# Width of the padded convolution row `u` in the short-conv mixer

A Trainium2 kernel in Tile, reviewed for correctness before it was run.

## The reference

~~~python
import jax, jax.numpy as jnp
from jax import lax
import numpy as np
D_MODEL = 1024
BATCH = 1
SEQ = 1024
DEPTH = 1
DEC_BATCH = 1
DEC_SEQ = 256
PAST_LEN = 128
N_MIXERS = 2
CONV_WIDTH = 3
MLSTM_HEADS = 8
QK_DIM = D_MODEL // (2 * MLSTM_HEADS)
V_DIM = D_MODEL // MLSTM_HEADS
QK_W = MLSTM_HEADS * QK_DIM
MLSTM_PROJ = 2 * QK_W + 2 * D_MODEL + 4 * MLSTM_HEADS
CHUNK = 128
D_FF = -(-8 * D_MODEL // (3 * 256)) * 256
EPS = 1e-6
kernel_name = "hybrid_conv_mlstm_bidir_encoder"
def rms_norm(x, g):
    xf = x.astype(jnp.float32)
    y = xf * lax.rsqrt(jnp.mean(xf * xf, axis=-1, keepdims=True) + EPS)
    return (y * g.astype(jnp.float32)).astype(x.dtype)
def short_conv_mixer(x, w_in, conv_w, w_out):
    S = x.shape[1]
    b, c, v = jnp.split(x @ w_in, 3, axis=-1)
    u = c * v
    pad = CONV_WIDTH // 2
    up = jnp.pad(u, ((0, 0), (pad, pad), (0, 0)))
    conv = sum(up[:, j:j + S] * conv_w[j] for j in range(CONV_WIDTH))
    return (b * conv) @ w_out
def mlstm_chunkwise(q, k, v, log_i, log_f):
    Bn, H, S, dk = q.shape
    dv = v.shape[-1]
    nc = S // CHUNK
    def to_chunks(a):
        return jnp.moveaxis(a.reshape((Bn, H, nc, CHUNK) + a.shape[3:]), 2, 0)
    xs = tuple(map(to_chunks, (q, k, v, log_i, log_f)))
    lower = jnp.tril(jnp.ones((CHUNK, CHUNK), dtype=bool))
    def step(carry, xs_c):
        C, n, m = carry
        qb, kb, vb, ib, fb = xs_c
        bcum = jnp.cumsum(fb, axis=-1)
        dmat = bcum[..., :, None] - bcum[..., None, :] + ib[..., None, :]
        dmat = jnp.where(lower, dmat, -jnp.inf)
        m_inter = bcum + m[..., None]
        m_t = jnp.maximum(m_inter, jnp.max(dmat, axis=-1))
        w_intra = jnp.exp(dmat - m_t[..., None])
        w_inter = jnp.exp(m_inter - m_t)
        scores = jnp.einsum('bhtd,bhsd->bhts', qb, kb) * w_intra
        num = (jnp.einsum('bhts,bhsv->bhtv', scores, vb)
               + w_inter[..., None] * jnp.einsum('bhtd,bhdv->bhtv', qb, C))
        den = jnp.sum(scores, axis=-1) + w_inter * jnp.einsum('bhtd,bhd->bht', qb, n)
        h = num / jnp.maximum(jnp.abs(den), jnp.exp(-m_t))[..., None]
        b_last = bcum[..., -1]
        d_last = b_last[..., None] - bcum + ib
        m_new = jnp.maximum(b_last + m, jnp.max(d_last, axis=-1))
        w_s = jnp.exp(d_last - m_new[..., None])
        decay = jnp.exp(b_last + m - m_new)
        C_new = decay[..., None, None] * C + jnp.einsum('bhs,bhsd,bhsv->bhdv', w_s, kb, vb)
        n_new = decay[..., None] * n + jnp.einsum('bhs,bhsd->bhd', w_s, kb)
        return (C_new, n_new, m_new), h
    init = (jnp.zeros((Bn, H, dk, dv), jnp.float32),
            jnp.zeros((Bn, H, dk), jnp.float32),
            jnp.zeros((Bn, H), jnp.float32))
    _, hs = lax.scan(step, init, xs)
    return jnp.moveaxis(hs, 0, 2).reshape(Bn, H, S, dv)
def mlstm_mixer(x, w_in, b_gate, norm_g, w_out):
    Bn, S, _ = x.shape
    H = MLSTM_HEADS
    proj = x @ w_in
    q, k, v, o, gates = jnp.split(
        proj, [QK_W, 2 * QK_W, 2 * QK_W + D_MODEL, 2 * QK_W + 2 * D_MODEL], axis=-1)
    def heads(a, d):
        return a.reshape(Bn, S, H, d).transpose(0, 2, 1, 3).astype(jnp.float32)
    qh = heads(q, QK_DIM) * (QK_DIM ** -0.5)
    kh = heads(k, QK_DIM)
    vh = heads(v, V_DIM)
    g = (gates.astype(jnp.float32) + b_gate.astype(jnp.float32)).transpose(0, 2, 1)
    i_f, f_f, i_b, f_b = jnp.split(g, 4, axis=1)
    h_fwd = mlstm_chunkwise(qh, kh, vh, i_f, jax.nn.log_sigmoid(f_f))
    flip = lambda a: jnp.flip(a, axis=2)
    h_bwd = flip(mlstm_chunkwise(flip(qh), flip(kh), flip(vh), flip(i_b),
                                 flip(jax.nn.log_sigmoid(f_b))))
    h = h_fwd + h_bwd
    h = h * lax.rsqrt(jnp.mean(h * h, axis=-1, keepdims=True) + EPS)
    h = h.transpose(0, 2, 1, 3).reshape(Bn, S, D_MODEL) * norm_g.astype(jnp.float32)
    h = (jax.nn.sigmoid(o.astype(jnp.float32)) * h).astype(x.dtype)
    return h @ w_out
def swiglu(x, w_in, w_out):
    gate, up = jnp.split(x @ w_in, 2, axis=-1)
    return (jax.nn.silu(gate) * up) @ w_out
def trunk(x, norms, conv_w_in, conv_w, conv_w_out,
          mlstm_w_in, mlstm_b_gate, mlstm_norm, mlstm_w_out, ffn_w_in, ffn_w_out):
    for i in range(DEPTH):
        j = i // N_MIXERS
        h = rms_norm(x, norms[i, 0])
        if i % N_MIXERS == 0:
            mix = short_conv_mixer(h, conv_w_in[j], conv_w[j], conv_w_out[j])
        else:
            mix = mlstm_mixer(h, mlstm_w_in[j], mlstm_b_gate[j], mlstm_norm[j], mlstm_w_out[j])
        x = x + rms_norm(mix, norms[i, 1])
        h = rms_norm(x, norms[i, 2])
        x = x + rms_norm(swiglu(h, ffn_w_in[i], ffn_w_out[i]), norms[i, 3])
    return x
def setup_inputs(seed: int = 0) -> dict:
    key = jax.random.key(seed)
    ks = jax.random.split(key, 16)
    n_conv = (DEPTH + N_MIXERS - 1) // N_MIXERS
    n_ml = DEPTH // N_MIXERS
    H = MLSTM_HEADS
    nrm = lambda k, s, scale: jax.random.normal(k, s, jnp.float32) * scale
    gb = jax.random.normal(ks[7], (n_ml, 4 * H), jnp.float32)
    gate_offset = jnp.concatenate([jnp.zeros((H,)), 3.0 * jnp.ones((H,)),
                                   jnp.zeros((H,)), 3.0 * jnp.ones((H,))]).astype(jnp.float32)
    return {
        "x_prompt": nrm(ks[0], (BATCH, SEQ, D_MODEL), 1.0),
        "x_sample": nrm(ks[1], (DEC_BATCH, DEC_SEQ, D_MODEL), 1.0),
        "norms": 1.0 + nrm(ks[2], (DEPTH, 4, D_MODEL), 0.05),
        "conv_w_in": nrm(ks[3], (n_conv, D_MODEL, 3 * D_MODEL), D_MODEL ** -0.5),
        "conv_w": nrm(ks[4], (n_conv, CONV_WIDTH, D_MODEL), CONV_WIDTH ** -0.5),
        "conv_w_out": nrm(ks[5], (n_conv, D_MODEL, D_MODEL), D_MODEL ** -0.5),
        "mlstm_w_in": nrm(ks[6], (n_ml, D_MODEL, MLSTM_PROJ), D_MODEL ** -0.5),
        "mlstm_b_gate": gate_offset + 0.3 * gb,
        "mlstm_norm": 1.0 + nrm(ks[8], (n_ml, D_MODEL), 0.05),
        "mlstm_w_out": nrm(ks[9], (n_ml, D_MODEL, D_MODEL), D_MODEL ** -0.5),
        "ffn_w_in": nrm(ks[10], (DEPTH, D_MODEL, 2 * D_FF), D_MODEL ** -0.5),
        "ffn_w_out": nrm(ks[11], (DEPTH, D_FF, D_MODEL), D_FF ** -0.5),
    }
def reference(x_prompt, x_sample, norms, conv_w_in, conv_w, conv_w_out,
              mlstm_w_in, mlstm_b_gate, mlstm_norm, mlstm_w_out, ffn_w_in, ffn_w_out):
    y_prompt = trunk(x_prompt, norms, conv_w_in, conv_w, conv_w_out,
                     mlstm_w_in, mlstm_b_gate, mlstm_norm, mlstm_w_out, ffn_w_in, ffn_w_out)
    y_sample = trunk(x_sample, norms, conv_w_in, conv_w, conv_w_out,
                     mlstm_w_in, mlstm_b_gate, mlstm_norm, mlstm_w_out, ffn_w_in, ffn_w_out)
    return (y_prompt, y_sample)
_drawn_inputs = setup_inputs
def setup_inputs(seed=0):
    import zlib
    import numpy as np
    out = dict(_drawn_inputs(seed))
    spreads = {}
    factors = {}
    for name, (base, spread) in spreads.items():
        noise = np.random.default_rng([zlib.crc32(name.encode()), seed]).standard_normal(out[name].shape)
        drawn = base * np.exp(spread * noise) if base else spread * noise
        out[name] = __import__('jax').numpy.asarray(drawn.astype(out[name].dtype))
    for name, factor in factors.items():
        out[name] = (out[name] * factor).astype(out[name].dtype)
    return out
~~~

## The kernel before

This version passed the check below.

~~~python
from contextlib import ExitStack
import concourse.bass as bass
import concourse.tile as tile
from concourse import mybir
from concourse._compat import with_exitstack
from concourse.masks import make_identity
F32 = mybir.dt.float32
F32R = mybir.dt.float32r
BF16 = mybir.dt.bfloat16
AF = mybir.ActivationFunctionType
ALU = mybir.AluOpType
P = 128
D = 1024
KD = D // P
KH = KD // 2
H = D // 2
SEQ_P, SEQ_S = 1024, 256
T = SEQ_P + SEQ_S
NT = T // P
F = 2816
KF = F // P
KP = KF // 2
EPS = 1e-6
CH = [(0, 512), (512, 512), (1024, 256)]
UNITS = [(0, 4), (1, 5), (2, 6), (3, 7), (8, 9)]
HALF = len(UNITS) * P
GROUPS = [[0]] + [[j, j + 1] for j in range(1, KP, 2)]
SLOTS = 23
@with_exitstack
def encoder_kernel(ctx: ExitStack, tc: tile.TileContext, xT, x, g0T, gB, cwT, w1, w2, w3, w4, out_p, out_s):
    nc = tc.nc
    PS = bass.MemoryType.PSUM
    const = ctx.enter_context(tc.tile_pool(name="const", bufs=1))
    tmp = ctx.enter_context(tc.tile_pool(name="tmp", bufs=3))
    mem = ctx.enter_context(tc.tile_pool(name="mem", bufs=1))
    ps = ctx.enter_context(tc.tile_pool(name="ps", bufs=8, space=PS))
    dram = ctx.enter_context(tc.tile_pool(name="dram", bufs=1, space=bass.MemoryType.DRAM))
    free = {
        "b": [f"b{i}" for i in range(SLOTS)],
        "a": [f"a{i}" for i in range(3)],
        "s": [f"s{i}" for i in range(2)],
    }
    held = {}
    def get(name, shape, dt=F32, kind="b"):
        if kind == "as":
            kind = "s" if free["s"] else "a"
        tag = free[kind].pop(0)
        t = mem.tile([P, *shape], dt, tag=tag, name=name)
        held[id(t)] = (t, tag)
        return t
    def put(*tiles):
        for t in tiles:
            tag = held.pop(id(t))[1]
            free[tag[0]].append(tag)
    nhalf = const.tile([P, 4], F32, tag="nhalf", name="nhalf")
    nc.vector.memset(nhalf, -0.5)
    g0 = const.tile([P, KD], F32, tag="g0", name="g0")
    nc.scalar.dma_start(g0, g0T)
    warm = const.tile([P, 4], F32, tag="warm", name="warm")
    nc.scalar.activation(warm, nhalf, AF.Copy)
    cw = const.tile([P, 3, KD], F32, tag="cw", name="cw")
    ident = const.tile([P, P], F32, tag="ident", name="ident")
    make_identity(nc, ident)
    x1d = dram.tile([NT, P, D], F32, tag="x1d", name="x1d")
    actd = dram.tile([len(UNITS), KP, P, 14 * P], F32, tag="actd", name="actd")
    def f32(ap):
        return ap.bitcast(F32)
    def split(hi, lo, src):
        nc.scalar.activation(hi, src, AF.Copy)
        nc.vector.tensor_tensor(out=lo, in0=src, in1=f32(hi), op=ALU.subtract)
    def sub(out, a, b):
        nc.vector.tensor_tensor(out=out, in0=a, in1=b, op=ALU.subtract)
    def add(out, a, b):
        return nc.vector.tensor_tensor(out=out, in0=a, in1=b, op=ALU.add)
    def mul(out, a, b):
        nc.vector.tensor_tensor(out=out, in0=a, in1=b, op=ALU.mult)
    def copy(out, a):
        nc.scalar.activation(out, a, AF.Copy)
    def new_ps(name):
        return ps.tile([P, 512], F32, tag="mm", name=name)
    def new_tmp(name):
        return tmp.tile([P, 512], F32, tag="ta", name=name, bufs=6)
    def rstd(dst, sums, n, pin=lambda ins: ins):
        pin(nc.vector.tensor_scalar(out=dst, in0=sums, scalar1=1.0 / D, scalar2=EPS, op0=ALU.mult, op1=ALU.add))
        nc.gpsimd.tensor_tensor(out=dst, in0=dst, in1=nhalf[:, :n], op=ALU.pow)
    def small(n, name, dt=F32):
        return tmp.tile([P, 4], dt, tag="small", name=name, bufs=8)[:, :n]
    def sumsq(parts, name, pin=lambda ins: ins):
        acc = small(2, name)
        for h, src in enumerate(parts):
            junk = new_tmp(f"j_{name}_{h}")
            nc.scalar.activation(junk, src, AF.Square, accum_out=acc[:, h : h + 1])
        tot = small(1, name + "t")
        pin(nc.vector.tensor_tensor(out=tot, in0=acc[:, 0:1], in1=acc[:, 1:2], op=ALU.add))
        rstd(tot, tot, 1, pin)
        return tot
    def halves(ap):
        return [ap[:, :H], ap[:, H:]]
    class Feat:
        def __init__(self, name, dt=F32, kinds=None):
            self.t = {(kh, c): get(f"{name}{kh}{c}", [KH, 512], dt) for kh in (0, 1) for c in (0, 1)}
            self.t[2] = get(f"{name}2", [KD, 256], dt)
        def ap(self, c, k):
            return self.t[2][:, k] if c == 2 else self.t[k // KH, c][:, k % KH]
        def tiles(self, i):
            if i >= 8:
                return [(0, KD, self.t[2][:, :, (i - 8) * P : (i - 7) * P])]
            t0 = i % 4 * P
            return [(kh * KH, KH, self.t[kh, i // 4][:, :, t0 : t0 + P]) for kh in (0, 1)]
        def put(self):
            put(*self.t.values())
    TERMS = ((0, 0), (0, 1), (1, 0))
    xf = Feat("x")
    hf = [Feat("hh", F32R), Feat("hl", F32R)]
    ones = const.tile([P, P], F32R, tag="ones", name="ones")
    nc.scalar.activation(ones, ident, AF.Copy, scale=0.0, bias=1.0)
    UW = T + 4
    u = get("u", [UW], kind="a")
    for col in (0, SEQ_P + 1, SEQ_P + 2, UW - 1):
        nc.vector.memset(u[:, col : col + 1], 0.0)
    r1 = get("r1", [T], kind="a")
    r2 = get("r2", [T], kind="a")
    def u_off(t):
        return 1 + t if t < SEQ_P else 3 + t
    idle = new_tmp("idle")
    nc.vector.memset(idle, 0.0)
    warmup = new_ps("warmup")
    for j in range(2):
        nc.tensor.matmul(warmup, idle[:, :P], idle, start=j == 0, stop=j == 1)
    def load_x(c, k0, k1):
        t0, n = CH[c]
        src = xT[k0:k1, :, t0 : t0 + n].rearrange("k p t -> p k t")
        dst = xf.t[2] if c == 2 else xf.t[k0 // KH, c]
        nc.sync.dma_start(dst if c == 2 else dst[:, k0 % KH : (k1 - 1) % KH + 1], src)
    stage = [get(f"stage{i}", [KH, 3 * P]) for i in (0, 1)]
    wd = w1.rearrange("(s d) p (k c) -> d k p s c", s=3, k=KD)
    for k in range(KD):
        load_x(0, k, k + 1)
        nc.sync.dma_start(stage[k // KH][:, k % KH].rearrange("p (s c) -> p s c", s=3), wd[0, k])
    nc.sync.dma_start(cw, cwT)
    def split_x(c, ks=range(KD)):
        for k in ks:
            s = g0[:, k : k + 1]
            nc.scalar.activation(hf[0].ap(c, k), xf.ap(c, k), AF.Copy, scale=s)
            nc.vector.scalar_tensor_tensor(
                out=hf[1].ap(c, k), in0=xf.ap(c, k), scalar=s, in1=f32(hf[0].ap(c, k)),
                op0=ALU.mult, op1=ALU.subtract,
            )
    rx = {}
    def sumsq_x(c):
        n = CH[c][1]
        rx[c] = small(n // P, f"rx{c}")
        for i2 in range(n // P // 2):
            rows = get(f"rows{c}_{i2}", [2, D])
            for h in range(2):
                i = 2 * i2 + h
                nc.sync.dma_start(rows[:, h], x[CH[c][0] // P + i])
                nc.scalar.activation(rows[:, h], rows[:, h], AF.Square, accum_out=rx[c][:, i : i + 1])
            put(rows)
    def stats(c):
        t0, n = CH[c]
        rstd(rx[c], rx[c], n // P)
        r = [small(n // P, f"r{p}{c}", F32R) for p in "hl"]
        split(*r, rx[c])
        bc = new_ps(f"bc{c}")
        dg = get(f"dg{c}", [2, n], F32R)
        for j in range(2):
            for i in range(n // P):
                nc.vector.tensor_scalar(
                    out=dg[:, j, i * P : (i + 1) * P], in0=ident, scalar1=f32(r[j][:, i : i + 1]),
                    scalar2=None, op0=ALU.mult,
                )
            nc.tensor.matmul(bc[:, :n], ones, dg[:, j], start=j == 0, stop=j == 1)
        put(dg)
        copy(r1[:, t0 : t0 + n], bc[:, :n])
        nc.scalar.activation(r2[:, t0 : t0 + n], bc[:, :n], AF.Square)
    pt, tb, cs = {}, {}, {}
    wt, raw = {}, {}
    ORDER = [("w1", s * KD + d) for d in range(KD) for s in (1, 2, 0)] + [("w2", k) for k in range(KD)]
    N1 = 3 * KD
    srcs = {"w1": w1, "w2": w2}
    def load_w(n):
        if n < len(ORDER) and n not in raw and n not in wt:
            kind, a = ORDER[n]
            raw[n] = get(f"{kind}r{n}", [D], kind="s")
            nc.sync.dma_start(raw[n], srcs[kind][a])
    def ensure_w(n):
        if n < len(ORDER) and n not in wt:
            load_w(n)
            wt[n] = get(f"{ORDER[n][0]}s{n}", [2, D], F32R)
            split(wt[n][:, 0], wt[n][:, 1], raw[n])
            put(raw.pop(n))
            load_w(n + 1)
    def mm1(n, chunks):
        s, d = (1, 2, 0)[n % 3], n // 3
        for c in chunks:
            pt[s, c] = new_ps(f"p{s}{d}_{c}")
        for k in range(KD):
            sl = slice(k * P, (k + 1) * P)
            for j, (w, part) in enumerate(TERMS):
                for c in chunks:
                    nc.tensor.matmul(
                        pt[s, c][:, : CH[c][1]], wt[n][:, w, sl], hf[part].ap(c, k),
                        start=k == 0 and j == 0, stop=k == KD - 1 and j == 2,
                    )
    def evac_c(d, c):
        t0, n = CH[c]
        cs[c] = new_tmp(f"cs{d}_{c}")
        mul(cs[c][:, :n], pt[1, c][:, :n], r2[:, t0 : t0 + n])
    def evac_v(d, c):
        t0, n = CH[c]
        uo = u_off(t0)
        mul(u[:, uo : uo + n], cs[c][:, :n], pt[2, c][:, :n])
    def conv(d, c):
        t0, n = CH[c]
        uo = u_off(t0) - 1
        tb[c] = new_tmp(f"tb{d}_{c}")
        t = tb[c][:, :n]
        nc.scalar.activation(t, u[:, uo : uo + n], AF.Copy, scale=cw[:, 0, d : d + 1])
        for j in (1, 2):
            nc.vector.scalar_tensor_tensor(
                out=t, in0=u[:, uo + j : uo + j + n], scalar=cw[:, j, d : d + 1], in1=t,
                op0=ALU.mult, op1=ALU.add,
            )
        mul(t, t, r1[:, t0 : t0 + n])
    def evac_b(d, c):
        n = CH[c][1]
        mul(zf.ap(c, d), tb[c][:, :n], pt[0, c][:, :n])
    for s in (1, 2, 0):
        pt[s, 0] = new_ps(f"p{s}0_0")
    for i in range(3):
        wt[i] = get(f"w1s{i}", [2, D], F32R)
    for k in range(KD):
        split_x(0, [k])
        for i in range(3):
            sl = slice(k * P, (k + 1) * P)
            src = (1, 2, 0)[i] * P
            split(wt[i][:, 0, sl], wt[i][:, 1, sl], stage[k // KH][:, k % KH, src : src + P])
        for i, s in enumerate((1, 2, 0)):
            sl = slice(k * P, (k + 1) * P)
            for j, (w, part) in enumerate(TERMS):
                nc.tensor.matmul(
                    pt[s, 0], wt[i][:, w, sl], hf[part].ap(0, k),
                    start=k == 0 and j == 0, stop=k == KD - 1 and j == 2,
                )
    put(*stage)
    load_x(1, 0, 4)
    load_x(1, 4, 8)
    split_x(1)
    sumsq_x(0)
    load_x(2, 0, 8)
    mm1(0, [1])
    split_x(2)
    xf.put()
    zf = Feat("z")
    mm1(1, [1])
    stats(0)
    evac_c(0, 0)
    evac_v(0, 0)
    sumsq_x(1)
    mm1(2, [1])
    sumsq_x(2)
    mm1(0, [2])
    mm1(1, [2])
    stats(1)
    evac_c(0, 1)
    evac_v(0, 1)
    conv(0, 0)
    evac_b(0, 0)
    put(wt.pop(0), wt.pop(1))
    ensure_w(3)
    mm1(2, [2])
    put(wt.pop(2))
    stats(2)
    evac_c(0, 2)
    evac_v(0, 2)
    ensure_w(4)
    for c in (1, 2):
        conv(0, c)
        evac_b(0, c)
    for n in range(3, N1):
        s, d = (1, 2, 0)[n % 3], n // 3
        ensure_w(n + 2)
        mm1(n, range(3))
        put(wt.pop(n))
        for c in range(3):
            {1: evac_c, 2: evac_v, 0: evac_b}[s](d, c)
        if s == 2:
            for c in range(3):
                conv(d, c)
    put(u, r1, r2)
    hf[0].put()
    hf[1].put()
    for k in range(KD):
        ensure_w(N1 + k)
    w2t = [wt.pop(N1 + k) for k in range(KD)]
    gb = get("gb", [2, D])
    for i in (0, 1):
        nc.sync.dma_start(gb[:, i], gB[i].partition_broadcast(P))
    ar = {(kh, c): get(f"ar{kh}{c}", [KH, 512]) for kh in (0, 1) for c in (0, 1)}
    hs = [get(f"hs{p}", [KD, 256], F32R) for p in "hl"]
    hts, mx, zs = {}, {}, {}
    def transposes(i):
        for q in range(2):
            o = new_ps(f"tr{i}_{q}")
            for k in range(4):
                nc.tensor.transpose(
                    o[:, k * P : (k + 1) * P], hts[i][:, (4 * q + k) * P : (4 * q + k + 1) * P], ident
                )
            ov = o.rearrange("p (k t) -> p k t", k=4)
            if i < 8:
                t0 = i % 4 * P
                dst = ar[q, i // 4][:, :, t0 : t0 + P]
                if q:
                    nc.vector.tensor_copy(dst, ov)
                else:
                    copy(dst, ov)
            else:
                t0 = (i - 8) * P
                split(*(h[:, 4 * q : 4 * q + 4, t0 : t0 + P] for h in hs), ov)
        put(hts.pop(i))
    def split_z(i):
        zs[i] = get(f"zs{i}", [2, KD, P], F32R)
        for k0, n, src in zf.tiles(i):
            split(zs[i][:, 0, k0 : k0 + n], zs[i][:, 1, k0 : k0 + n], src)
    def mm2(*tiles, ks=range(KD)):
        for i in tiles:
            if i not in mx:
                mx[i] = [new_ps(f"mx{i}_{h}") for h in range(2)]
        for k in ks:
            for i in tiles:
                for j, (w, part) in enumerate(TERMS):
                    for h in range(2):
                        nc.tensor.matmul(
                            mx[i][h], zs[i][:, part, k], w2t[k][:, w, h * H : (h + 1) * H],
                            start=k == 0 and j == 0, stop=k == KD - 1 and j == 2,
                        )
    def after_mm2(i):
        put(zs.pop(i))
        xt = xts.pop(i)
        o = mx.pop(i)
        r = sumsq(o, f"n1_{i}")
        x1 = get(f"x1_{i}", [D], kind="a")
        for h in range(2):
            sl = slice(h * H, (h + 1) * H)
            nc.vector.scalar_tensor_tensor(
                out=x1[:, sl], in0=o[h], scalar=r, in1=gb[:, 0, sl], op0=ALU.mult, op1=ALU.mult
            )
        add(x1, x1, xt)
        put(xt)
        nc.sync.dma_start(x1d[i], x1)
        r = sumsq(halves(x1), f"n2_{i}")
        hts[i] = get(f"ht{i}", [D], kind="s")
        nc.vector.scalar_tensor_tensor(out=hts[i], in0=x1, scalar=r, in1=gb[:, 1], op0=ALU.mult, op1=ALU.mult)
        put(x1)
    ORDER2 = [i for uu in UNITS for i in uu]
    xts = {}
    def load_xt(i):
        xts[i] = get(f"xt{i}", [D], kind="a")
        nc.sync.dma_start(xts[i], x[i])
    raw3, t3 = {}, {}
    def load_w3(f):
        if f < KF:
            raw3[f] = get(f"w3r{f}", [4, 512])
            nc.sync.dma_start(raw3[f][:, 0:4:3], w3[f].rearrange("p (b c) -> p b c", b=2))
            nc.sync.dma_start(raw3[f][:, 1:3], w3[KF + f].rearrange("p (b c) -> p b c", b=2))
    def sums(rw, part=(0, 1)):
        if 0 in part:
            sub(rw[:, 0], rw[:, 1], rw[:, 0])
            sub(rw[:, 1], rw[:, 2], rw[:, 1])
        if 1 in part:
            sub(rw[:, 2], rw[:, 2], rw[:, 0])
            sub(rw[:, 3], rw[:, 3], rw[:, 2])
    def make(f, what):
        if f >= KF:
            return
        if what == "sums":
            sums(raw3[f])
            return
        blocks = {"g": slice(0, 4, 3), "u": slice(1, 3), "t13": slice(0, 2), "t24": slice(2, 4)}[what]
        t = t3[what, f] = get(f"w3{what}{f}", [2, 2, 512], F32R)
        split(t[:, 0], t[:, 1], raw3[f][:, blocks])
        sums_made[f] = sums_made.get(f, 0) + what.startswith("t")
        if sums_made[f] == 2:
            put(raw3.pop(f))
    sums_made = {}
    cb = {}
    def make_c(name, src):
        cb[name] = [get(f"{name}{p}", [KH, 512], F32R) for p in "hl"]
        for k in (0, 2):
            split(cb[name][0][:, k : k + 2], cb[name][1][:, k : k + 2], src[:, k : k + 2])
    def product(out, stat, mov, first, last, n=512):
        for k in range(KH):
            for j, (w, part) in enumerate(TERMS):
                nc.tensor.matmul(
                    out[:, :n], stat(w, k), mov(part, k),
                    start=first and k == 0 and j == 0, stop=last and k == KH - 1 and j == 2,
                    skip_group_check=not first and n == 512,
                )
    load_xt(ORDER2[0])
    load_xt(ORDER2[1])
    split_z(ORDER2[0])
    split_z(ORDER2[1])
    for n, i in enumerate(ORDER2):
        last = n == NT - 1
        if n == 0:
            mm2(i, ORDER2[1])
        elif n > 1:
            mm2(i, ks=range(KH))
            if last:
                put(*w2t[:KH])
            transposes(ORDER2[n - 2])
            mm2(i, ks=range(KH, KD))
        if last:
            put(*w2t[KH:])
        after_mm2(i)
        if n and not last:
            split_z(ORDER2[n + 1])
            load_xt(ORDER2[n + 1])
        if n == 6:
            put(*(zf.t[kh, c] for kh in (0, 1) for c in (0, 1)))
            load_w3(0)
            for what in ("g", "u", "sums"):
                make(0, what)
        if n == 8:
            put(zf.t[2])
            make_c("a11", ar[0, 0])
    a11, a12, a21, a22 = ar[0, 0], ar[1, 0], ar[0, 1], ar[1, 1]
    make_c("a12", a12)
    add(a21, a21, a22)
    sub(a11, a21, a11)
    make(0, "t24")
    make_c("s2", a11)
    s3 = get("s3", [KH, 512])
    nc.gpsimd.tensor_tensor(out=s3, in0=a22, in1=a11, op=ALU.subtract)
    make(0, "t13")
    make_c("s1", a21)
    put(a21)
    make_c("s3", s3)
    put(s3)
    nc.gpsimd.tensor_tensor(out=a12, in0=a12, in1=a11, op=ALU.subtract)
    put(a11)
    A11, A12, S1, S2, S3, S4, A22 = range(7)
    act = {}
    act_left = set(range(KP))
    def spill(j):
        a, b = act.pop(2 * j), act.pop(2 * j + 1)
        a11, a21, a12, a22 = a[:, 0], a[:, 1], b[:, 0], b[:, 1]
        def part(c, src):
            st = get(f"st{j}_{c}", [2, HALF], F32R, kind="as" if j == KP - 1 else "s")
            split(st[:, 0], st[:, 1], src)
            for p in range(2):
                nc.sync.dma_start(
                    actd[:, j, :, (2 * c + p) * P : (2 * c + p + 1) * P].rearrange("u p t -> p u t"),
                    f32(st[:, p]).rearrange("p (u t) -> p u t", t=P),
                )
            put(st)
        part(A11, a11)
        yield
        part(A12, a12)
        yield
        part(A22, a22)
        yield
        add(a21, a21, a22)
        yield
        part(S1, a21)
        yield
        sub(a11, a21, a11)
        yield
        part(S2, a11)
        yield
        sub(a22, a22, a11)
        yield
        part(S3, a22)
        yield
        sub(a12, a12, a11)
        yield
        part(S4, a12)
        put(a, b)
        act_left.discard(j)
    def ffn_in(f):
        def W(what, b):
            return lambda w, k: t3[what, f][:, w, b, k * P : (k + 1) * P]
        def C(name):
            return lambda part, k: cb[name][part][:, k]
        def S(k0):
            return lambda part, k: hs[part][:, k0 + k]
        def done(what, *names):
            if what:
                put(t3.pop((what, f)))
            if final:
                for name in names:
                    put(*cb.pop(name))
                while not {0, 1} <= set(made) and step():
                    pass
        late, final = f == 0, f == KF - 1
        X, Y, Z = (new_ps(f"{q}{f}") for q in "xyz")
        SG, SU = (new_ps(f"{q}{f}") for q in ("sg", "su"))
        c11, c12, c22, g2 = (new_tmp(f"{q}{f}") for q in ("c11_", "c12_", "c22_", "g2_"))
        a = get(f"act{f}", [2, HALF], kind="a")
        act[f] = a
        product(X, W("g", 0), C("a11"), True, True)
        copy(c11, X)
        if not late:
            product(SG, W("g", 0), S(0), True, False, 256)
        done(None, "a11")
        product(Y, W("g", 1), C("a12"), True, True)
        add(c11, c11, Y)
        nc.scalar.activation(c11, c11, AF.Silu)
        if not late:
            product(SG, W("g", 1), S(KH), False, True, 256)
            done("g", "a12")
            make(f + 1, "g")
        load_w3(f + 2 if f else 1)
        if f:
            make(f + 1, "u")
            make(f + 1, "sums")
        product(X, W("t24", 0), C("s2"), False, True)
        done(None, "s2")
        copy(c12, X)
        if late:
            make_c("a22", ar[1, 1])
            put(ar[1, 1])
            make_c("s4", ar[1, 0])
            put(ar[1, 0])
            make(1, "g")
        product(Z, W("t13", 0), C("s1"), True, True)
        product(X, W("t13", 1), C("s3"), False, True)
        copy(c22, X)
        add(c22, c22, Z)
        done("t13", "s1", "s3")
        if f:
            make(f + 1, "t13")
            product(SU, W("u", 0), S(0), True, False, 256)
        else:
            transposes(ORDER2[-2])
            transposes(ORDER2[-1])
            put(gb)
            make(1, "u")
            make(1, "sums")
        product(X, W("t24", 1), C("a22"), False, True)
        done("t24", "a22")
        nc.scalar.activation(g2, X, AF.Silu)
        mul(a[:, 1, :512], g2, c22)
        if f:
            make(f + 1, "t24")
            product(SU, W("u", 1), S(KH), False, True, 256)
        else:
            make(1, "t13")
        product(Z, W("u", 1), C("s4"), False, True)
        add(c12, c12, Z)
        mul(a[:, 0, :512], c11, c12)
        if late:
            for o, what in ((SG, "g"), (SU, "u")):
                for b in (0, 1):
                    product(o, W(what, b), S(b * KH), b == 0, b == 1, 256)
            done("g")
            make(1, "t24")
            load_w3(2)
        done("u", "s4")
        gs = new_tmp(f"gs{f}")
        nc.scalar.activation(gs[:, :256], SG[:, :256], AF.Silu)
        mul(
            a[:, :, 512:HALF],
            gs[:, :256].rearrange("p (h t) -> p h t", h=2),
            SU[:, :256].rearrange("p (h t) -> p h t", h=2),
        )
        if f % 2 and not final:
            for _ in spill(f // 2):
                pass
    t4, raw4 = {}, {}
    def pieces():
        return len(free["a"]) + len(free["s"]) - bool(act_left)
    def load_w4():
        j = len(raw4)
        if j < KP and pieces() >= 2:
            raw4[j] = [get(f"w4r{j}{h}", [2, 512], kind="as") for h in (0, 1)]
            nc.sync.dma_start(raw4[j][0], w4[2 * j].rearrange("p (b c) -> p b c", b=2))
            for b in (0, 1):
                nc.sync.dma_start(raw4[j][1][:, b], w4[2 * j + 1][:, (1 - b) * H : (2 - b) * H])
    def w4_steps():
        for gi, grp in enumerate(GROUPS):
            yield 1, grp[0]
            b11 = get(f"w4b11_{gi}", [len(grp), 2, 512], F32R)
            for jn, j in enumerate(grp):
                (ra, rb), t = raw4[j], {"b11": b11[:, jn]}
                copy(t["b11"][:, 0], ra[:, 0])
                sub(t["b11"][:, 1], ra[:, 0], f32(t["b11"][:, 0]))
                def block(what, src):
                    t[what] = get(f"w4{what}_{j}", [2, 2, 512], F32R)
                    copy(t[what][:, 0], src)
                def low(what, src):
                    sub(t[what][:, 1], src, f32(t[what][:, 0]))
                yield 1, j
                block("b22", rb)
                low("b22", rb)
                yield 0, j
                sub(ra[:, 0], ra[:, 1], ra[:, 0])
                sub(ra[:, 1], rb[:, 0], ra[:, 1])
                yield 1, j
                block("t13", ra)
                sub(rb[:, 0], rb[:, 0], ra[:, 0])
                sub(rb[:, 1], rb[:, 1], rb[:, 0])
                yield 1, j
                block("t24", rb)
                low("t13", ra)
                yield 0, j
                low("t24", rb)
                put(ra, rb)
                made[j] = t
                yield 0, grp[min(jn + 1, len(grp) - 1)]
            t4[gi] = b11
    made = {}
    w4_gen = w4_steps()
    w4_next = [next(w4_gen)]
    STREAM = [(gi, ui) for gi in range(len(GROUPS)) for ui in range(len(UNITS))]
    ut = {}
    asked = [0]
    def load_units(upto):
        while asked[0] < min(upto, len(STREAM)) and len(free["b"]) >= len(GROUPS[STREAM[asked[0]][0]]):
            n = asked[0]
            gi, ui = STREAM[n]
            grp = GROUPS[gi]
            for j in grp:
                t = ut[n, j] = get(f"ut{ui}_{j}", [6, 2, P], F32R)
                nc.sync.dma_start(f32(t), actd[ui, j][:, : 12 * P].rearrange("p (c h t) -> p c h t", c=6, h=2))
            t = ut[n] = tmp.tile([P, 2, 2, P], F32R, tag="ta", name=f"ut{ui}_{gi}l", bufs=6)
            nc.sync.dma_start(
                f32(t[:, : len(grp)]),
                actd[ui, grp[0] : grp[-1] + 1, :, 12 * P :].rearrange("j p (h t) -> p j h t", h=2),
            )
            asked[0] += 1
    def step(keep=0):
        load_w4()
        if not w4_next[0]:
            return False
        places, j = w4_next[0]
        if j not in raw4 or places and len(free["b"]) < places + keep:
            return False
        w4_next[0] = next(w4_gen, None)
        return True
    ys = {}
    def unit_products(n):
        gi, ui = STREAM[n]
        grp = GROUPS[gi]
        first, last = gi == 0, gi == len(GROUPS) - 1
        end = n == len(STREAM) - 1
        i0, i1 = UNITS[ui]
        bank = {}
        def run(q, c, what, b, start, dst, cols, copies):
            if start:
                bank[q] = new_ps(f"{q}o{gi}_{ui}")
            for jn, j in enumerate(grp):
                w = made[j][what]
                for m, (wp, ap) in enumerate(TERMS):
                    nc.tensor.matmul(
                        bank[q], ut[n][:, jn, ap] if c == A22 else ut[n, j][:, c, ap],
                        w[:, wp] if what == "b11" else w[:, wp, b],
                        start=start and jn == 0 and m == 0, stop=jn == len(grp) - 1 and m == 2,
                        skip_group_check=not start,
                    )
            y = ys[dst][:, cols * H : (cols + 1) * H]
            if first and copies:
                copy(y, bank[q])
            else:
                add(y, y, bank[q])
        def free_t(what):
            if ui == len(UNITS) - 1:
                if what == "b11":
                    put(t4[gi])
                else:
                    put(*(made[j][what] for j in grp))
        yield run("x", A11, "b11", 0, True, i0, 0, True)
        free_t("b11")
        yield run("z", S1, "t13", 0, True, i1, 1, True)
        yield run("x", S2, "t24", 0, False, i0, 1, True)
        yield run("z", S4, "b22", 0, False, i0, 1, False)
        if end:
            run("x", S3, "t13", 1, False, i1, 1, False)
            finish_right(i0)
            finish_right(i1)
        yield run("y", A12, "b22", 1, True, i0, 0, False)
        free_t("b22")
        if not end:
            run("x", S3, "t13", 1, False, i1, 1, False)
        free_t("t13")
        for j in grp:
            put(ut.pop((n, j)))
        yield
        if end:
            finish_left(i0)
        run("x", A22, "t24", 1, False, i1, 0, True)
        free_t("t24")
        if end:
            finish_left(i1)
            for i, h in ((i0, 0), (i1, 0), (i1, 1), (i0, 1)):
                scale(i, h)
        elif last:
            for i in UNITS[ui]:
                finishing.append(finish(i))
    tail = {}
    finishing = []
    def squares(acc, i, hs_):
        for h in hs_:
            junk = get(f"j_n3_{i}_{h}", [512], kind="as")
            nc.scalar.activation(junk, halves(ys[i])[h], AF.Square, accum_out=acc[:, h : h + 1])
            put(junk)
    def out_row(i):
        return out_p[i] if i < 8 else out_s[i - 8]
    def finish(i):
        acc, r = small(2, f"n3_{i}"), small(1, f"n3_{i}t")
        squares(acc, i, (0, 1))
        add(r, acc[:, 0:1], acc[:, 1:2])
        rstd(r, r, 1)
        yield
        y = ys[i]
        nc.vector.scalar_tensor_tensor(out=y, in0=y, scalar=r, in1=tail["g3"], op0=ALU.mult, op1=ALU.mult)
        nc.gpsimd.tensor_tensor(out=y, in0=y, in1=tail[i], op=ALU.add)
        nc.sync.dma_start(out_row(i), y)
    def scale_g(i, h):
        mul(halves(tail["yg", i])[h], halves(ys[i])[h], halves(tail["g3"])[h])
    def finish_right(i):
        tail["acc", i], tail["r", i] = small(2, f"n3e{i}"), small(1, f"n3r{i}")
        tail["part", i] = small(1, f"n3p{i}")
        tail["yg", i] = get(f"yg{i}", [D], kind="as")
        squares(tail["acc", i], i, (1,))
        nc.vector.tensor_scalar(
            out=tail["part", i], in0=tail["acc", i][:, 1:2], scalar1=1.0 / D, scalar2=EPS, op0=ALU.mult, op1=ALU.add
        )
        scale_g(i, 1)
    def finish_left(i):
        r = tail["r", i]
        squares(tail["acc", i], i, (0,))
        scale_g(i, 0)
        nc.vector.tensor_scalar(
            out=r, in0=tail["acc", i][:, 0:1], scalar1=1.0 / D, scalar2=tail["part", i],
            op0=ALU.mult, op1=ALU.add,
        )
        nc.gpsimd.tensor_tensor(out=r, in0=r, in1=nhalf[:, :1], op=ALU.pow)
    def scale(i, h):
        y = halves(ys[i])[h]
        nc.vector.scalar_tensor_tensor(
            out=y, in0=halves(tail["yg", i])[h], scalar=tail["r", i], in1=halves(tail[i])[h],
            op0=ALU.mult, op1=ALU.add,
        )
        (nc.sync, nc.scalar)[h].dma_start(halves(out_row(i))[h], y)
    def load_x1(ui):
        if "g3" not in tail:
            tail["g3"] = get("g3", [D], kind="as")
            nc.sync.dma_start(tail["g3"], gB[2].partition_broadcast(P))
        t = get(f"x1l{ui}", [2, D])
        for h, i in enumerate(UNITS[ui]):
            tail[i] = t[:, h]
            nc.sync.dma_start(tail[i], x1d[i])
    for f in range(KF):
        ffn_in(f)
    for ui, (i0, i1) in enumerate(UNITS):
        yt = get(f"y{ui}", [2, D])
        ys[i0], ys[i1] = yt[:, 0], yt[:, 1]
    rest = spill(KP - 1)
    def extra():
        if finishing and next(finishing[0], True):
            finishing.pop(0)
    before = None
    with tc.manual_schedule():
        load_units(1)
        for n, (gi, ui) in enumerate(STREAM):
            load_units(n + 1)
            while not set(made).issuperset(GROUPS[gi]):
                if not step():
                    if next(rest, True):
                        raise RuntimeError("no place for the weights")
            if gi == len(GROUPS) - 1:
                load_x1(ui)
            cur = unit_products(n)
            for slot in range(6):
                if slot == 2 and before:
                    for _ in before:
                        pass
                    load_units(n + 2)
                next(cur)
                load_units(n + 2)
                extra()
                keep = len(GROUPS[min(gi + 1, len(GROUPS) - 1)]) if asked[0] < n + 2 else 0
                if gi == 0 or slot % 2:
                    step(keep)
                else:
                    next(rest, None)
            before = cur
        for _ in before:
            pass
        while finishing:
            extra()
def kernel(
    x_prompt, x_sample, norms, conv_w_in, conv_w, conv_w_out,
    mlstm_w_in, mlstm_b_gate, mlstm_norm, mlstm_w_out, ffn_w_in, ffn_w_out,
):
    import numpy as np
    import concourse.bacc as bacc
    from concourse.bass_utils import run_bass_kernel_spmd
    a = np.ascontiguousarray
    def tiled(w, nm):
        return a(np.asarray(w).reshape(KD, P, nm, P).transpose(2, 1, 0, 3).reshape(nm, P, D))
    x = np.concatenate([np.asarray(x_prompt)[0], np.asarray(x_sample)[0]], axis=0)
    nr = np.asarray(norms)[0]
    ins = {
        "xT": a(x.T.reshape(KD, P, T)),
        "x": a(x.reshape(NT, P, D)),
        "g0T": a(nr[0].reshape(KD, P).T),
        "gB": a(nr[1:4]),
        "cwT": a(np.asarray(conv_w)[0].reshape(3, KD, P).transpose(2, 0, 1)),
        "w1": tiled(conv_w_in[0], 3 * KD),
        "w2": a(np.asarray(conv_w_out)[0].reshape(KD, P, D)),
        "w3": tiled(ffn_w_in[0], 2 * KF),
        "w4": a(np.asarray(ffn_w_out)[0].reshape(KF, P, D)),
    }
    outs = {"out_p": (SEQ_P // P, P, D), "out_s": (SEQ_S // P, P, D)}
    nc = bacc.Bacc("TRN2", target_bir_lowering=False, num_devices=1, dynamic_dma_scratch_size=1024)
    args = [nc.dram_tensor(k, v.shape, F32, kind="ExternalInput").ap() for k, v in ins.items()]
    args += [nc.dram_tensor(k, s, F32, kind="ExternalOutput").ap() for k, s in outs.items()]
    with tile.TileContext(nc) as tc:
        encoder_kernel(tc, *args)
    r = run_bass_kernel_spmd(nc, [ins], core_ids=[0])
    got = r.results[0]
    return (
        got["out_p"].reshape(1, SEQ_P, D),
        got["out_s"].reshape(1, SEQ_S, D),
    )
~~~

## The change

The gated product `c * v` is kept for all 1280 tokens in one row buffer `u`, with zero columns around the prompt and the sample so that the three-tap convolution can read shifted windows without special cases at the ends. The change allocates the row with more room, `T + 16` columns instead of `T + 4`, which makes its length a whole number of 64-byte blocks. The zeroed columns are still named through `SEQ_P` and `UW`, and the offsets from `u_off` stay as they were.

~~~diff
--- before.py
+++ after.py
@@ -113,9 +113,9 @@
     xf = Feat("x")
     hf = [Feat("hh", F32R), Feat("hl", F32R)]
     ones = const.tile([P, P], F32R, tag="ones", name="ones")
     nc.scalar.activation(ones, ident, AF.Copy, scale=0.0, bias=1.0)
-    UW = T + 4
+    UW = T + 16
     u = get("u", [UW], kind="a")
     for col in (0, SEQ_P + 1, SEQ_P + 2, UW - 1):
         nc.vector.memset(u[:, col : col + 1], 0.0)
     r1 = get("r1", [T], kind="a")
~~~

## The check

The check is the build for the chip, then a run in the instruction-level simulator with its race detector on. The run must end, and the outputs must be finite and agree with the reference within bounds. The ways it can end:

A. it passes
B. a data race: two accesses to the same memory (SBUF, PSUM or DRAM) that nothing orders, a PSUM bank conflict among them
C. a semaphore race: a wait that different increments can meet, or an increment or clear that is not ordered with a wait and can change what the wait sees
D. deadlock or hang: instructions wait on each other for ever, whether the build finds the cycle, the simulator stops, or the run times out
E. NaN or inf turns up in an output or on the way
F. wrong values: finite, but they differ from the reference by more than the check allows
G. a read of memory that was never written or still holds another tile's data, or an access out of bounds
H. the build refuses the kernel: no space, an operand or instruction that the hardware rules do not allow, or a check of the builder such as low-precision accumulation
I. the chip stops the program with an error

## The review, before the run

**Layout of `u`, the only changed buffer.** Its writers are the four one-column memsets and `evac_v`. Its reader is `conv`.

- With `T = 1280`, `UW` goes from 1284 to 1296.
- `for col in (0, SEQ_P + 1, SEQ_P + 2, UW - 1)` zeroed columns 0, 1025, 1026 and 1283. It now zeroes 0, 1025, 1026 and 1295.
- `u_off` returns `1 + t` below 1024 and `3 + t` from there on. `evac_v` therefore writes 1..512, 513..1024 and 1027..1282 for the three chunks.
- Columns 1283..1294 now have no writer.

**Reads, chunk by chunk.** `conv` starts at `uo = u_off(t0) - 1` and reads `u[:, uo + j : uo + j + n]` for j = 0, 1, 2.

- c = 0: `uo` = 0, so it reads 0..513. Column 0 is zeroed and 1..513 come from chunks 0 and 1.
- c = 1: `uo` = 512, so it reads 512..1025. Column 1025 is zeroed.
- c = 2: `uo` = 1026 and n = 256. Tap 0 reads 1026..1281 and tap 1 reads 1027..1282. Tap 2 reads 1028..1283.

Column 1283 is the right-hand zero of the sample. The old code wrote it as `UW - 1`; the new code never writes it. Column 1295, which is now zeroed, is never read. The access stays inside the tile, so no bounds check objects.

**What the column holds.** `u` is the first `get(..., kind="a")`, so it takes tag `a0` before any other tile. No earlier owner left bytes there, so the stale-tile refusal does not apply. The simulator's fill for unwritten memory is NaN, and that is what tap 2 reads.

**Where it goes.** In `conv(0, 2)` the `scalar_tensor_tensor` multiplies NaN by `cw[:, 2, d]` and adds it to the last column of `t`. `mul(t, t, r1…)` and `evac_b` carry it into `zf.ap(2, d)` at column 255, on all partitions and for all eight d. `mm2` for tile 9 then gives row 127 entirely NaN, the sum of squares and `x1` follow, and so does `hs`.

In `spill`, `sub(a11, a21, a11)` mixes tile 8 with tile 9, so row 127 of tile 8 is affected too. `out_s` cannot be finite. Any finiteness check on the way would stop at the first `conv` of chunk 2.

**Ordering.** The memsets, `evac_v` and `conv` all go through the tile `u`, so Tile orders them. For each d, `conv(d, c)` reads before the next `evac_v` rewrites the row, and that order is derived from the same tile. The change adds no new engine and no semaphore.

**Space.**
- The 23 `b` slots of 8192 B take 188,416 B per partition.
- The `a` slots take about 15.4 KB and the two `s` slots 10,240 B.
- `ta` takes 12,288 B; `small` and the constants take about 1.5 KB.
- The sum is about 227,840 B. The Trainium skill's SBUF page gives 224 KiB active, which is 229,376 B, less the 1024 B of scratch that the kernel asks for.
- `u` grows by 48 B at most, so it should still fit, though the margin is only some hundreds of bytes.

**Unchanged and safe.**
- PSUM use, the eight `mm` banks and the start/stop flags are untouched.
- The `free`/`held` bookkeeping sees the same tags in the same order. Later users of `a0`, such as `xt` (4096 B), `act` (5120 B) and `x1` (4096 B), are smaller than `u`.
- The prompt side keeps its zeros at 0 and 1025, and the sample keeps its left zero at 1026.

**Least trust:** `UW - 1` as the name of the sample's right-hand zero. It equals `u_off(T - 1) + 1` = 1283 only when `UW` is `T + 4`.

The remaining doubt is whether the tool reports the unwritten read itself or the NaN it delivers. Since unwritten memory is filled rather than refused, the NaN is the likelier report.

A 2%, B 1%, C 0.5%, D 0.5%, E 58%, F 3%, G 31%, H 3.5%, I 0.5%

Forecast: E.

## The result

The version read memory that it had not written, or went out of bounds.

~~~text
RuntimeError: Attempt to read data for sbuf tensor u_100 (id: 27) accessed memory that's partially uninitialized
~~~

## The repair

A later version passed the same check. Against the failing version:

~~~diff
--- before.py
+++ after.py
@@ -116,7 +116,7 @@
     nc.scalar.activation(ones, ident, AF.Copy, scale=0.0, bias=1.0)
     UW = T + 16
     u = get("u", [UW], kind="a")
-    for col in (0, SEQ_P + 1, SEQ_P + 2, UW - 1):
+    for col in (0, SEQ_P + 1, SEQ_P + 2, T + 3):
         nc.vector.memset(u[:, col : col + 1], 0.0)
     r1 = get("r1", [T], kind="a")
     r2 = get("r2", [T], kind="a")
~~~

## Why

**The fault.** The change widens `u` from `UW = T + 4` to `UW = T + 16`. With `T = 1280`, `UW` goes from 1284 to 1296. The line `for col in (0, SEQ_P + 1, SEQ_P + 2, UW - 1)` uses `UW - 1` for the sample's right-hand zero, and that name now moves with the width. Before the change it was column 1283; after it, column 1295.

The column that the convolution needs did not move. `u_off` is unchanged, so the sample's last token lies at `3 + 1279` = 1282 and its right neighbour is 1283.

**Who writes what.**
- The memsets write columns 0, 1025, 1026 and 1295.
- `evac_v` writes 1..512, 513..1024 and 1027..1282 for chunks 0, 1 and 2.
- Columns 1283..1294 have no writer.

**Who reads what.** Only `conv` reads `u`, at `uo + j : uo + j + n` with `uo = u_off(t0) - 1`.
- Chunk 0 reads within 0..513 and chunk 1 within 512..1025, all written.
- For chunk 2, `uo` is 1026 and `n` is 256. Tap 0 reads 1026..1281 and tap 1 reads 1027..1282, both fully written.
- Tap 2 reads 1028..1283. Of its 256 columns, 255 are written and one is not.

That matches the tool's wording, "accessed memory that's partially uninitialized", on tensor `u_100`. In code order the first such read is the `j = 2` `scalar_tensor_tensor` of `conv(0, 2)`, which follows `evac_v(0, 2)`. The message does not name the instruction; this placement comes from counting the ranges. The run stopped at the read, so it never reached a check of the outputs.

`u` is the first tile taken with `kind="a"`, so its slot had no earlier owner. The bytes were unwritten rather than another tile's.

**The repair.** It changes one term: `UW - 1` becomes `T + 3`, which is 1283. The right-hand zero is again where tap 2 reads it, as in the version before the change, where `UW - 1` was also 1283.

This is a cure and not a silencing. The convolution needs a zero to the right of the last sample token, as the reference's `jnp.pad` gives, and the memset now supplies it. A memset of the whole row would also have stopped the message, but it is not needed: columns 1284..1295 are still unwritten in the repaired version, and nothing reads them.

`UW = T + 16` stays in the repaired version and that version passes. The width by itself is therefore harmless, and the larger row fits in SBUF. The offsets in `u_off`, the other three zeroed columns, and the code of `evac_v` and `conv` are unchanged and needed no repair.

**Not settled.** The run does not show what the outputs would have been had the read been allowed. By the code, the error would enter the last sample token's row; a NaN there would also spread through `sub(a11, a21, a11)` into row 127 of tile 8. Neither was run.

## On a chip

By the code, yes: nothing would write column 1283, so tap 2 would multiply whatever bytes lie there by `cw[:, 2, d]` and add them to the last sample token, and at least the last row of `out_s` would be wrong unless those bytes happened to be zero or too small a value to matter. This rests on the code alone; nothing shown states what a chip's SBUF holds before its first write, and no chip run is shown.

## The review in hindsight

The review named the cause exactly: "Column 1283 is the right-hand zero of the sample. The old code wrote it as `UW - 1`; the new code never writes it." It also named the read that meets it, tap 2 of chunk 2. It chose E, however, and the result is G, to which it gave 31%.

The step that went wrong is "Since unwritten memory is filled rather than refused, the NaN is the likelier report." It assumed that a NaN fill means the read itself goes through, and that only its product is caught. The tool message shows that in this run the read touching unwritten bytes was refused outright, although by the count above just one of its 256 columns was unwritten.

The review's own trace already held the order of events: the unwritten column is read by the `scalar_tensor_tensor` in `conv(0, 2)` before any NaN can be produced. Where the question is how the kernel fails first, that read comes ahead of everything the review derived from it.

The conclusion that the larger row fits and the ranges for the other chunks hold up: the repair keeps `T + 16` and passes.

## What to carry to other kernels

When a buffer's size changes, find every index written in terms of that size and recompute it against the readers. A pad position should follow the data's layout, here the last token's offset plus one, and not the end of the allocation. List written and read column ranges side by side for each tap or shift; here a single missing column stopped the run even though the access lies inside the tile. In this run the simulator reported the read as uninitialised before any NaN reached an output.
